# A change to a kernel

A Trainium2 kernel in Tile. Each change is traced through the code before it is run; then its result is given, and at the end why.

## The inputs

From the reference program:

~~~python
D_MODEL = 1024
BATCH = 1
SEQ = 512
DEPTH = 2
GRID_W = 64
CTX_LEN = 256
N_BRANCH = 4
BRANCH_W = 512
HY_CH = 512
HY_ORDER = 2
HY_BANDS = 16
HY_EMB = 1 + 2 * HY_BANDS
HY_FFN = 64
HY_MIN_DECAY = 3.07
HY_MAX_DECAY = 15.35
GA_HEADS = 4
GA_KV = 2
GA_HD = 128
ML_HEADS = 4
ML_HD = 128
ML_CHUNK = 64
ML_GATES = 2 * 2 * ML_HEADS
WA_HEADS = 8
WA_KV = 2
WA_HD = 64
WINDOW = 128
Q_BLOCK = 128
ROPE_BASE = 10000.0
D_FF = 4 * D_MODEL
EPS = 1e-6
NEG_INF = -1e30
HY_COLS = 3 * HY_CH
GA_COLS = (GA_HEADS + 2 * GA_KV) * GA_HD
ML_COLS = 4 * ML_HEADS * ML_HD + ML_GATES
WA_COLS = (WA_HEADS + 2 * WA_KV) * WA_HD
GATE_COLS = N_BRANCH * D_MODEL
N_IN = HY_COLS + GA_COLS + ML_COLS + WA_COLS + GATE_COLS
kernel_name = "hybrid_parallel_gated_diffusion_block"
_first_inputs = setup_inputs
_narrow_inputs = setup_inputs
~~~

The reference program's inputs, by name, type and shape:

~~~text
x: float32 [1, 512, 1024]
c: float32 [1, 1024]
ctx: float32 [1, 256, 1024]
c_ctx: float32 [1024]
w_mod: float32 [2, 1024, 6144]
b_mod: float32 [2, 6144]
ln1_g: float32 [2, 1024]
ln2_g: float32 [2, 1024]
w_in: float32 [2, 1024, 9488]
hy_conv_w: float32 [2, 3, 1536]
hy_conv_b: float32 [2, 1536]
hy_pe_w1: float32 [2, 33, 64]
hy_pe_b1: float32 [2, 64]
hy_freq: float32 [2, 2, 64]
hy_pe_w2: float32 [2, 64, 64]
hy_pe_b2: float32 [2, 64]
hy_pe_w3: float32 [2, 64, 2048]
hy_decay: float32 [2, 2048]
hy_skip: float32 [2, 2, 512]
ga_q_g: float32 [2, 128]
ga_k_g: float32 [2, 128]
ml_conv_w: float32 [2, 3, 1024]
ml_conv_b: float32 [2, 1024]
ml_gate_b: float32 [2, 16]
ml_norm_g: float32 [2, 512]
wa_sink: float32 [2, 8]
w_up: float32 [2, 4, 512, 1024]
w_out: float32 [2, 1024, 1024]
mlp_w1: float32 [2, 1024, 4096]
mlp_b1: float32 [2, 4096]
mlp_w2: float32 [2, 4096, 1024]
mlp_b2: float32 [2, 1024]
final_g: float32 [1024]
~~~

## The kernel

This version passes the check below. Parts that the changes do not touch are left out, as marked.

~~~python
import itertools
import math
from collections import deque
from contextlib import ExitStack
import numpy as np
import concourse.bass as bass
import concourse.tile as tile
from concourse import mybir
from concourse._compat import with_exitstack
F32 = mybir.dt.float32
F32R = mybir.dt.float32r
I32 = mybir.dt.int32
AF = mybir.ActivationFunctionType
ALU = mybir.AluOpType
AX = mybir.AxisListType
PSUM = bass.MemoryType.PSUM
DRAM = bass.MemoryType.DRAM
P = 128
D = 1024
KD = D // P
SEQ = 512
CTX = 256
TOT = SEQ + CTX
DEPTH = 2
EPS = 1e-6
NEG = -1e30
HY0, GA0, ML0, WA0, GT0 = 0, 1536, 2560, 4624, 5392
LAT = (0, SEQ)
CTXS = (SEQ, CTX)
NT, NS = 17, 8
LEAD = 7.0
PACE = {"hy0": 6, "hy1": 6}
WT = {"wa1": 4.0, "wa2": 1.2, "waq": 6.0, "wak": 3.0, "gap": 5.0, "gaq": 2.0, "ga1": 4.0, "ga2": 1.4, "gas": 6.0,
     "mla": 5.0, "mlb": 3.5, "mlc": 1.7, "mld": 4.0, "mlh": 5.0, "ml1": 1.0, "ml2": 5.0, "ml3": 2.5, "hy1": 2.0, "hy2": 1.2, "hy3": 3.5, "hy4": 5.0, "hy5": 3.0,
     "sp1": 3.0, "sp2": 2.5, "sp3": 1.2, "sp4": 0.5, "eager": 1, "hold": 0.5, "lr": 3.0, "ns": 2.5, "nm": 3.0}
MAGIC = 12582912.0
class Unit:
    def __init__(self, lab, body, pre=None, kind=None, end=False, after=0.0):
        self.lab, self.body, self.pre, self.kind, self.end, self.after = lab, body, pre, kind, end, after
        self.loaded = False
VROWS = [
    ("b_mod", 48), ("ln1_g", 8), ("ln2_g", 8), ("hy_conv_w", 36), ("hy_conv_b", 12), ("hy_skip", 8),
    ("ml_conv_w", 24), ("ml_conv_b", 8), ("ml_norm_g", 4), ("mlp_b1", 32), ("mlp_b2", 8),
    ("ga_q_g", 1), ("ga_k_g", 1),
]
def host_constants():
    f8, f4 = np.float64, np.float32
    c = {"ident": np.eye(P, dtype=f4)}
    s = np.arange(P)[:, None]
    rel = np.arange(3 * P)[None, :] - P
    c["mask_w"] = np.where(np.abs(s - rel) <= P, 0.0, NEG).astype(f4)
    pos = np.arange(SEQ)
    row, col = (pos // 64).astype(f4), (pos % 64).astype(f4)
    for nm, hd in (("ga", 128), ("wa", 64)):
        q = hd // 4
        inv = (np.float32(10000.0) ** (-np.arange(q, dtype=f4) / f4(q))).astype(f4)
        cos, sin = np.zeros((P, SEQ), f4), np.zeros((P, SEQ), f4)
        for p in range(P):
            d = p % hd
            ang = ((row if d < hd // 2 else col) * inv[d % q]).astype(f4).astype(f8)
            sg = -1.0 if (d // q) % 2 == 0 else 1.0
            cos[p], sin[p] = np.cos(ang), sg * np.sin(ang)
        c[nm + "_cos"], c[nm + "_sin"] = cos, sin
    for n in (SEQ, CTX):
        N = 2 * n
        bins = np.concatenate([np.arange(n // 2), n - 1 - np.arange(n // 2)])
        tt = np.arange(n // 2)
        phi = 2 * np.pi * ((2 * bins[None, :] + 1) * (2 * tt[:, None] + 1) % (4 * N)) / (4 * N)
        sg = np.where(bins % 2 == 0, 1.0, -1.0)[None, :]
        ap, am = np.cos(phi) + sg * np.sin(phi), np.cos(phi) - sg * np.sin(phi)
        tau = np.concatenate([np.arange(0, n, 2), np.arange(1, n, 2)])
# ... lines 72 to 87 left out
def hybrid_block(ctx: ExitStack, tc: tile.TileContext, I, C, out, dbg=None, stop=None):
    nc = tc.nc
    dbg = dbg or {}
    cp = ctx.enter_context(tc.tile_pool(name="const", bufs=1))
    hp = ctx.enter_context(tc.tile_pool(name="hpool", bufs=1))
    rp = ctx.enter_context(tc.tile_pool(name="raw", bufs=4))
    wp = ctx.enter_context(tc.tile_pool(name="wsplit", bufs=6))
    sp = ctx.enter_context(tc.tile_pool(name="slots", bufs=1))
    tp = ctx.enter_context(tc.tile_pool(name="tiny", bufs=18))
    pp = ctx.enter_context(tc.tile_pool(name="psum", bufs=1, space=PSUM))
    dp = ctx.enter_context(tc.tile_pool(name="scratch", bufs=1, space=DRAM))
    cnt, ph, clk, last, busy = [0], ["pre"], [0.0], [None], [False]
    def uid(s):
        cnt[0] += 1
        return f"{ph[0]}__{s}_{cnt[0]}"
    def slot(dt=F32, name="s"):
        return sp.tile([P, TOT], dt, tag="t", name=uid(name), bufs=NT)
    def big(dt=F32, name="s"):
        return sp.tile([P, 1024], dt, tag="s", name=uid(name), bufs=NS)
    def tiny(w, name="t"):
        return tp.tile([P, w], F32, tag=f"t{w}", name=uid(name))
    def p2():
        return pp.tile([P, 1024], F32, tag="p2", name=uid("p2"), bufs=2)
    def p1():
        return pp.tile([P, 512], F32, tag="p1", name=uid("p1"), bufs=2)
    def pf1():
        return pp.tile([P, 512], F32, tag="m", name=uid("m"), bufs=2)
    def yslot():
        return sp.tile([P, TOT], F32R, tag="y", name=uid("y"), bufs=8)
    def fslot(name):
        return sp.tile([P, TOT], F32, tag="y", name=uid(name), bufs=8)
    def gslot():
        return sp.tile([P, TOT], F32, tag="g", name=uid("g"), bufs=4)
    def acc_tile(segs, filler=False):
        if filler:
            return [(t0, n, pf1()[:, :n]) for t0, n in segs]
        w, t = span(segs), p2()
        return [(w.start, w.stop - w.start, t[:, w])]
    def dram(shape, name):
        return dp.tile(shape, F32, tag=name, name=name)
    def dump(name, ap, dst=None):
        if name in dbg:
            nc.sync.dma_start(dbg[name] if dst is None else dst(dbg[name]), ap)
    def const(name, shape, src=None, dt=F32, eng=None):
        t = cp.tile(shape, dt, tag=name, name=name)
        if src is not None:
            (eng or nc.sync).dma_start(t, src)
        return t
    def ts(o, i, a, b, op0, op1=None, eng=None):
        if op1 is None:
            (eng or nc.vector).tensor_scalar(o, i, a, None, op0)
        else:
            (eng or nc.vector).tensor_scalar(o, i, a, b, op0, op1)
    def tt(o, a, b, op, eng=None):
        (eng or nc.vector).tensor_tensor(o, a, b, op)
    def stt(o, a, s, b, op0, op1):
        nc.vector.scalar_tensor_tensor(o, a, s, b, op0, op1)
    def act(o, i, f, bias=0.0, scale=1.0, accum=None):
        if accum is None:
            nc.scalar.activation(o, i, f, bias=bias, scale=scale)
        else:
            nc.scalar.activation(o, i, f, bias=bias, scale=scale, accum_out=accum)
    def low(H, L, src, heng=None, leng=None):
        if heng is nc.vector:
            nc.vector.tensor_copy(H, src)
        else:
            nc.scalar.copy(H, src)
        tt(L, src, H.bitcast(F32), ALU.subtract, eng=leng)
    def after(ins, prev):
        if prev is not None:
            tc.add_manual_dep(ins.ins, prev.ins.name, mybir.DependencyInfo(
                mybir.DependencyClass.NoSync, mybir.DependencyReason.DATA), reason="order")
    def in_order(ins, cost):
        after(ins, last[0])
        last[0] = ins
        clk[0] += cost
    def mm(ps, a, b, start, stop_, pos=None):
        n = int(np.prod(ps.shape[1:]))
        if a.dtype == F32R:
            cost = n * (0.43e-3 if n >= 256 else 1.7e-3)
        else:
            cost = max(n * 1.7e-3, 0.214)
        if pos is None:
            in_order(nc.tensor.matmul(ps, lhsT=a, rhs=b, start=start, stop=stop_), cost)
        else:
            in_order(nc.tensor.matmul(ps, lhsT=a, rhs=b, start=start, stop=stop_, tile_position=pos),
                     cost * ps.shape[0] / P)
    def mm3(ps, a, b, start, stop_):
        mm(ps, a[0], b[0], start, False)
        mm(ps, a[0], b[1], False, False)
        mm(ps, a[1], b[0], False, stop_)
    def tr(o, i):
        n = i.partition_size() if hasattr(i, "partition_size") else i.shape[0]
        in_order(nc.tensor.transpose(o, i, ident[:n, :n]), 0.109)
    ident = const("ident", [P, P], C["ident"], eng=nc.scalar)
    mask_r = const("mask_r", [P, 3 * P], dt=F32R)
    ident_r = const("ident_r", [P, P], dt=F32R)
    mask_f, mask_b = mask_r[:, 0:P].bitcast(F32), mask_r[:, 2 * P : 3 * P].bitcast(F32)
    nc.vector.tensor_copy(ident_r, ident)
    ones = const("ones", [P, 1])
    nc.vector.memset(ones, 1.0)
# ... lines 189 to 198 left out
    vbase, r0 = {}, 0
    for nm, cnt_ in VROWS:
        vbase[nm] = r0
        r0 += cnt_
    nvrow = r0
    EARLY = 56
    def load_vectors(l):
        vt = cp.tile([P, 256], F32, tag=f"vec{l}", name=f"vec{l}")
        raw = []
        def loads(early, eng):
            if not raw:
                raw.extend([slot(name="vraw"), slot(name="vraw")])
                nc.gpsimd.memset(raw[1][:, :P], 0.0)
            for nm, k in VROWS:
                b = vbase[nm]
                if (b < EARLY) != early:
                    continue
                src = I[nm][l]
                if len(src.shape) == 2:
                    src = src.rearrange("a (r c) -> (a r) c", c=P)
                else:
                    src = src.rearrange("(r c) -> r c", c=P)
                o = 0
                while o < k:
                    m = min(k - o, P - (b + o) % P)
                    ins = eng.dma_start(raw[(b + o) // P][(b + o) % P : (b + o) % P + m, :P], src[o : o + m, :])
                    if not early:
                        after(ins, newest[0])
                    o += m
        def turn(early):
            ps = p1()
            if early:
                tr(ps[:, 0:EARLY], raw[0][0:EARLY, :P])
                nc.vector.tensor_copy(vt[:, 0:EARLY], ps[:, 0:EARLY])
                return
            for j in range(2):
                tr(ps[:, j * P : (j + 1) * P], raw[j][:, :P])
            nc.vector.tensor_copy(vt[:, EARLY:256], ps[:, EARLY:256])
        return vt, loads, turn
    def vcol(vt, nm, i=0):
        b = vbase[nm] + i
        return vt[:, b : b + 1]
    def rawtile():
        return rp.tile([P, 512], F32, tag="raw", name=uid("raw"))
    def whalf():
        return [wp.tile([P, 512], F32R, tag=f"w{x}", name=uid(f"w{x}")).rearrange("p (k n) -> p k n", k=4) for x in "HL"]
    newest = [None]
    def load(src):
        raw = rawtile().rearrange("p (k n) -> p k n", k=4)
        if callable(src):
            src(raw)
        else:
            newest[0] = nc.sync.dma_start(raw, src.rearrange("(k p) n -> p k n", p=P))
        H, L = whalf()
        low(H, L, raw, leng=nc.gpsimd)
        return H, L
    def wcols(src, x):
        return src[512 * x : 512 * x + 512]
    def proj(ps, halves, mov):
        last_ = len(halves) - 1
        for x, half in enumerate(halves):
            if half is None:
                continue
            H, L = half
# ... lines 263 to 269 left out
    def now(g):
        for lat in g:
            clk[0] += lat or 0.0
    def span(segs):
        a = min(s[0] for s in segs)
        b = max(s[0] + s[1] for s in segs)
        return slice(a, b)
    def rsqrt_cols(o, src, n, scale=1.0):
        a, y, t = tiny(8, "ra"), tiny(8, "ry"), tiny(8, "rt")
        A, Y, T = a[:, :n], y[:, :n], t[:, :n]
        ts(A, src, scale, EPS, ALU.mult, ALU.add)
        ts(Y.bitcast(I32), A.bitcast(I32), -0.5, float(0x5F3759DF), ALU.mult, ALU.add)
        ts(A, A, -0.5, None, ALU.mult)
        for i in range(3):
            tt(T, Y, Y, ALU.mult)
            tt(T, T, A, ALU.mult)
            stt(o if i == 2 else Y, T, 1.5, Y, ALU.add, ALU.mult)
    def bcast_cols(ps, cols, n):
        for j in range(n):
            mm(ps[:, j * P : (j + 1) * P], cols[:, j : j + 1].to_broadcast([P, P]), ident, True, True)
# ... lines 290 to 294 left out
    def silu_c():
        act(cc[0:16, 128:256], cc[0:16, :P], AF.Silu)
    def turn_c():
        pcc = p1()
        tr(pcc[:, 0:16], cc[0:16, 128:256])
        nc.vector.tensor_copy(scp[:, :, 0:2], pcc[:, 0:16].rearrange("p (v k) -> p k v", v=2))
# ... lines 301 to 304 left out
    def mod_finish(l, vt, j, ev):
        pm = pf1()
        for b in range(4):
            tr(pm[:, b * P : (b + 1) * P], ev[:, b * P : (b + 1) * P])
        bb = vbase["b_mod"] + 4 * j
        s4 = tiny(8, "s4").rearrange("p (b v) -> p b v", b=4)
        nc.vector.tensor_reduce(s4, pm.rearrange("p (b g v) -> p b v g", b=4, g=4)[:, :, 0:2, :], AX.X, ALU.add)
        tt(modT[l][:, 4 * j : 4 * j + 4, :], s4, vt[:, bb : bb + 4].unsqueeze(2).to_broadcast([P, 4, 2]), ALU.add)
    def mod_block(l, vt, j):
        S = {}
        def pre(b, x):
            def f():
                S[b, x] = rawtile().rearrange("p (k n) -> p k n", k=4)
                c0 = j * 512 + b * P
                nc.sync.dma_start(S[b, x], I["w_mod"][l][512 * x : 512 * x + 512, c0 : c0 + P].rearrange("(k p) n -> p k n", p=P))
            return f
        def body(b, x):
            if x == 0:
                S["ps"] = pf1()
                if b == 0:
                    S["ev"] = gslot()
            ps, rv = S["ps"], S.pop((b, x))
            for g in range(4):
                mm(ps[32 * g : 32 * g + 32, 0:P], scp[:, 4 * x + g, :], rv[:, g, :], x == 0, x == 1, pos=(0, 32 * g))
            if x:
                nc.scalar.copy(S["ev"][:, b * P : (b + 1) * P], ps[:, 0:P])
            return
            yield
        def finish():
            mod_finish(l, vt, j, S["ev"])
            return
            yield
# ... lines 337 to 339 left out
    def mod_scale(l, vt, which, gname):
        t = cp.tile([P, KD, 2], F32, tag=f"msc{l}{which}", name=f"msc{l}_{which}")
        g = vt[:, vbase[gname] : vbase[gname] + KD].unsqueeze(2).to_broadcast([P, KD, 2])
        stt(t, modT[l][:, which * 8 : which * 8 + 8, :], 1.0, g, ALU.add, ALU.mult)
        return t
    def rms_stat(xs, segs, got, by_seg=False):
# ... lines 346 to 359 left out
        ps, pb, r = p1(), p2(), tiny(8, "r")
# ... lines 361 to 368 left out
    def norm_mod(xs, segs, pb, sc, sh, hH, hL):
# ... lines 370 to 372 left out
        def turn(e, ins):
            after(ins, tail.get(e))
            tail[e] = ins
        A, V, G = nc.scalar, nc.vector, nc.gpsimd
        for x in range(2):
            for t0, n in segs:
                q, v = slice(t0, t0 + n), 0 if t0 == 0 else 1
                ks = range(4 * x, 4 * x + 4)
                T = {}
# ... lines 382 to 384 left out
                def first(k):
                    if k % 4 == 3:
                        turn("P", G.tensor_tensor(T[k][:, q], xs[k][:, q], pc[:, q], ALU.mult))
                    else:
                        turn("V", V.scalar_tensor_tensor(T[k][:, q], xs[k][:, q], col(sc, k), pb[:, q], ALU.mult, ALU.mult))
                def second(k):
                    t, H, L = T[k][:, q], hH[:, k, q], hL[:, k, q]
                    if k % 4 == 3:
                        turn("A", A.activation(t, t, AF.Identity, bias=col(sh, k), scale=col(sc, k)))
                        turn("A", A.copy(H, t))
                        turn("P", G.tensor_tensor(L, t, H.bitcast(F32), ALU.subtract))
                    else:
                        turn("A", A.activation(H, t, AF.Identity, bias=col(sh, k)))
                        turn("V", V.scalar_tensor_tensor(L, t, col(sh, k), H.bitcast(F32), ALU.add, ALU.subtract))
# ... lines 399 to 409 left out
    def conv3(u, ps, w0, w1, w2, b):
        cuts = []
        for t0, n, ap in ps:
            cuts += [(t0, n, ap)] if n <= 512 else [(t0, 512, ap[:, :512]), (t0 + 512, n - 512, ap[:, 512:])]
        for t0, n, ap in cuts:
            e = t0 + n
            act(u[:, t0:e], ap, AF.Identity, bias=b, scale=w1)
            stt(u[:, t0 + 1 : e], ap[:, : n - 1], w0, u[:, t0 + 1 : e], ALU.mult, ALU.add)
            stt(u[:, t0 : e - 1], ap[:, 1:], w2, u[:, t0 : e - 1], ALU.mult, ALU.add)
    rs_t, ntn = {}, {}
    def sine(o, src, b, fr, n):
        a, r = fslot(name="sa"), fslot(name="sr")
        A, R = a[0:64, :n], r[0:64, :n]
        ts(A, src, b, fr, ALU.add, ALU.mult)
        ts(R, A, 1.0 / (2 * math.pi), MAGIC, ALU.mult, ALU.add)
        ts(R, R, MAGIC, None, ALU.subtract)
        c1 = 6.28125
        c2 = float(np.float32(2 * math.pi - c1))
        stt(A, R, -c1, A, ALU.mult, ALU.add)
        stt(A, R, -c2, A, ALU.mult, ALU.add)
        ts(A, A, 3.1415925, -3.1415925, ALU.min, ALU.max)
        return nc.scalar.activation(o, A, AF.Sin, bias=0.0, scale=1.0)
# ... lines 432 to 440 left out
        ps = pf1()
# ... lines 442 to 445 left out
        ps = pf1()
# ... lines 447 to 454 left out
    def spectrum_inputs(l, n):
        kt = n // P
        tabs = []
        for nm in ("fc", "fs"):
# ... lines 459 to 465 left out
        def fetch(o, hf):
            dec, w3 = fslot(name="dec"), fslot(name="w3")
            for d in range(2):
                c0 = (o * 2 + d) * 512 + hf * 256
                dst = slice(d * 256, d * 256 + 256)
                nc.sync.dma_start(dec[:, dst], I["hy_decay"][l : l + 1, c0 : c0 + 256].partition_broadcast(P))
                for x in range(2):
                    nc.sync.dma_start(w3[64 * x : 64 * x + 64, dst], I["hy_pe_w3"][l][:, c0 : c0 + 256])
            return dec, w3
        parts = [(o, hf) for o in range(2) for hf in range(2)]
        return tabs, rs, parts, fetch, fetch(*parts[0])
    def filter_spectrum(l, n, inputs):
        kt, nb = n // P, n // 256
        h2, sd = hidden[l, n], spec[l, n]
        tabs, rs, parts, fetch, ahead = inputs
        for i, (o, hf) in enumerate(parts):
# ... lines 482 to 535 left out
            yield WT["sp4"]
    def filters(l, ns):
        for n in ns:
            wait = filter_hidden(l, n, nc.scalar if l == 0 and n == SEQ else nc.sync)
            next(wait)
            yield 0.0
            inputs = spectrum_inputs(l, n)
            yield 9.0
            yield from wait
            yield from filter_spectrum(l, n, inputs)
    def hview(hH, hL):
        return lambda k: (hH[:, k, :], hL[:, k, :])
    def intake(l, specs, mov):
        def weights(col, segs, permute, use):
            w = I["w_in"][l][:, col : col + P]
            return [load((lambda raw, x=x: permute(raw, x)) if permute else wcols(w, x)) for x in range(2)]
# ... lines 552 to 556 left out
        for i, (col, segs, permute, use) in enumerate(specs):
            W = ahead
# ... lines 559 to 564 left out
    def evac(dst, ps, f=None):
        for t0, n, ap in ps:
            (f or nc.scalar.copy)(dst[:, t0 : t0 + n], ap)
    def tokens_major(v, segs):
        dst = p2()
        for t0, n in segs:
            for j in range(t0 // P, (t0 + n) // P):
                tr(dst[:, j * P : (j + 1) * P], v[:, j * P : (j + 1) * P])
        return dst
    def window_branch(l, vt, mov, segs, ymk, late):
# ... lines 575 to 580 left out
        def rope(ps, sg):
            s, sw = slot(name="wr"), slot(name="wsw")
            evac(s, ps)
            if LAT in sg:
                for b in range(8):
                    o = (b ^ 1) * 16
                    nc.sync.dma_start(sw[b * 16 : b * 16 + 16, 0:512], s[o : o + 16, 0:512])
            return s, sw
        def rope2(s, sw, sg):
            q = span(sg)
            if LAT in sg:
                tt(sw[:, 0:512], sw[:, 0:512], sin[:, 0:512], ALU.mult, eng=nc.gpsimd)
                tt(s[:, 0:512], s[:, 0:512], cos[:, 0:512], ALU.mult)
                tt(s[:, 0:512], s[:, 0:512], sw[:, 0:512], ALU.add)
            return s
        half = lambda r: slice(64 * r, 64 * r + 64)
        def stack_q(s, sg):
            q = span(sg)
            X = [slot(F32R, "wqX") for _ in range(2)]
            for r in range(2):
                a, b = half(r), half(1 - r)
                nc.scalar.copy(X[r][a, q], s[a, q])
                tt(X[r][b, q], s[a, q], X[r][a, q].bitcast(F32), ALU.subtract)
            return X
        def stack_k(s):
            HH, L = [slot(F32R, "wkH") for _ in range(2)], slot(F32R, "wkL")
            for r in range(2):
                a, b = half(r), half(1 - r)
                nc.scalar.copy(HH[r][a, :TOT], s[a, :TOT])
                nc.vector.tensor_copy(HH[r][b, :TOT], s[a, :TOT])
                tt(L[a, :TOT], s[a, :TOT], HH[r][a, :TOT].bitcast(F32), ALU.subtract)
            return HH, L
        full = [LAT, CTXS]
        nblk = 6 if CTXS in segs else 4
        K, Q, Y, PY = {}, {}, {}, {}
        def query(j):
            def perm(raw, x):
                for r in range(2):
                    c0 = WA0 + (j + 4 * r) * 64
                    nc.sync.dma_start(raw[:, :, r * 64 : r * 64 + 64],
                                      wcols(I["w_in"][l][:, c0 : c0 + 64], x).rearrange("(k p) n -> p k n", p=P))
            def use(ps):
                Q[j] = rope(ps, segs)
            return 0, segs, perm, use
        def use_k(ps):
            K[0] = rope(ps, full)
# ... lines 627 to 631 left out
        V = slot(name="wV")
        done = nc.vector.tensor_copy(V[:, :TOT], pt[:, :TOT])
# ... lines 634 to 639 left out
        def next_query(j):
            yield from intake(l, [query(j)], mov)
            yield WT["waq"]
            Q[j] = stack_q(rope2(*Q[j], segs), segs)
        def step(j, i, r):
                    X = Q[j][r]
# ... lines 646 to 691 left out
                    PT = slot(name="wpt")
# ... lines 693 to 715 left out
    def global_branch(l, vt, mov, segs, ymk):
# ... lines 717 to 720 left out
        nc.sync.dma_start(cs[:, 512:1024], C["ga_sin"])
        def take(ps, nm, lat=True):
            s, sq, sw = slot(name="gr"), slot(name="gsq"), slot(name="gsw")
            evac(s, ps, lambda d, a: act(d, a, AF.Identity, scale=vcol(vt, nm)))
            if lat:
                for b in range(4):
                    o = (b ^ 1) * 32
                    nc.sync.dma_start(sw[b * 32 : b * 32 + 32, 0:512], s[o : o + 32, 0:512])
            evac(sq, ps, lambda d, a: act(d, a, AF.Square))
            return s, sq, sw
        def prep(s, sq, sw, sg, normed):
# ... lines 732 to 751 left out
            H, L = slot(F32R, "gqH"), slot(F32R, "gqL")
# ... lines 753 to 755 left out
        K, Q, Y = {}, {}, {}
        def key(kv):
            def use_k(ps):
                K[kv] = take(ps, "ga_k_g")
            def use_v(ps):
                V = slot(name="vT")
                evac(V, ps)
                K[kv] += (V,)
            return [(GA0 + 512 + kv * P, full, None, use_k), (GA0 + 768 + kv * P, full, None, use_v)]
        def query(h):
            def use(ps):
                Q[h] = take(ps, "ga_q_g")
            return GA0 + h * P, segs, None, use
        def rows(kv, h):
            yield from intake(l, (key(kv) if kv is not None else []) + [query(h)], mov)
            if kv is not None:
                s, sq, sw, v = K[kv]
                pt = tokens_major(v, full)
                V = slot(name="gV")
                nc.vector.tensor_copy(V[:, :TOT], pt[:, :TOT])
                kH, kL, _ = yield from prep(s, sq, sw, full, True)
                K[kv] = kH, kL, V
            else:
                yield WT["gaq"]
            Q[h] = yield from prep(*Q[h], segs, False)
        def step(h, i):
# ... lines 782 to 802 left out
            PT = big(name="gpt")
# ... lines 804 to 823 left out
    def mlstm_branch(l, vt, mov, segs, ymk):
# ... lines 825 to 828 left out
        raw = rawtile()
        nc.sync.dma_start(raw[:, :128].rearrange("p (k n) -> p k n", k=KD),
                          I["w_in"][l][:, ML0 + 2048 : ML0 + 2064].rearrange("(k p) n -> p k n", p=P))
        W = []
        for x in range(2):
            H, L = (t.rearrange("p k n -> p (k n)") for t in whalf())
# ... lines 835 to 846 left out
        G = slot(name="mG")
        evac(G, pg, lambda d, a: ts(d, a, gb[:, 0:1], None, ALU.add))
        def silu_conv(ps, ci, sg):
            u, o = slot(name="mu"), slot(name="mq")
            conv3(u, ps, vcol(vt, "ml_conv_w", ci), vcol(vt, "ml_conv_w", 8 + ci),
                  vcol(vt, "ml_conv_w", 16 + ci), vcol(vt, "ml_conv_b", ci))
            q = span(sg)
            th = slot(name="mth")
            act(th[:, q], u[:, q], AF.Tanh, scale=0.5)
            stt(o[:, q], th[:, q], 1.0, u[:, q], ALU.add, ALU.mult)
            return o
# ... lines 858 to 860 left out
        S = {}
        def head(h):
            T = {}
            def use(nm, f):
                def g(ps):
                    T[nm] = f(ps)
                return g
            def take_v(ps):
                v = slot(name="vT")
                evac(v, ps)
                return v
# ... lines 872 to 877 left out
            V = big(name="mV")
# ... lines 879 to 883 left out
        def columns():
# ... lines 885 to 898 left out
            B, A, M = slot(name="mB"), slot(name="mA"), slot(name="mM")
# ... lines 900 to 921 left out
            R = big(name="mR")
# ... lines 923 to 941 left out
        def mix(h):
            q, k, Vv = S[h]
            kq = [big(name="kq"), big(name="kq")]
            for j in range(4):
                ps = p1()
                mm(ps, k[:, j * P : (j + 1) * P], q[:, 0:512], True, True)
                yield 0.0
                act(kq[j // 2][:, (j % 2) * 512 : (j % 2) * 512 + 512], ps, AF.Copy, scale=hs / 4)
            kqc = None
            if with_c:
                kqc = slot(name="kqc")
                ps = p1()
                for j in range(2):
                    mm(ps[:, j * 256 : j * 256 + 256], k[:, 512 + j * P : 512 + (j + 1) * P], q[:, 512:TOT], True, True)
                act(kqc[:, 0:512], ps, AF.Copy, scale=hs / 4)
            pk = p1()
# ... lines 958 to 962 left out
            for d in range(2):
                cidx = 32 * d + h
                MB, MD = big(name="MB"), slot(name="MD")
# ... lines 966 to 976 left out
                for j in range(2):
                    mm(pS[:, 0:129], kw[:, j * P : (j + 1) * P], Vv[:, 4 + j, :], j == 0, j == 1)
                nc.scalar.copy(ST[:, 0:129], pS[:, 0:129])
                qs = big(name="qs")
# ... lines 981 to 983 left out
                for j in range(4):
                    o = (j % 2) * 512
                    wt = Wt[j // 2]
                    bias = colA[:, j, cidx : cidx + 1]
                    act(wt[:, o + j * P : o + (j + 1) * P], MD[:, j * P : (j + 1) * P], AF.Exp, bias=bias)
                    lo, hi = (0, j * P) if d else ((j + 1) * P, 512)
                    if hi > lo:
                        act(wt[:, o + lo : o + hi], MB[:, lo:hi], AF.Exp, bias=bias)
                    lo, hi = (0, (j + 1) * P) if d else (j * P, 512)
                    tt(wt[:, o + lo : o + hi], wt[:, o + lo : o + hi], kq[j // 2][:, o + lo : o + hi], ALU.mult)
                yield WT["ml2"]
                pn = p2()
                off = lambda i: (i // 2) * 512 + (i % 2) * 129
                for i in range(4):
                    js = range(i, 4) if d else range(0, i + 1)
                    po = pn[:, off(i) : off(i) + 129]
                    for x, j in enumerate(js):
                        o = (j % 2) * 512 + i * P
                        mm(po, Wt[j // 2][:, o : o + P], Vv[:, j, :], x == 0, False)
                    mm(po, qs[:, i * P : (i + 1) * P], ST[:, 0:129], False, True)
                def finish_h(view4, ecol, base, nt):
                    st = tiny(8, "mst")
# ... lines 1006 to 1009 left out
                    ec = ecol.rearrange("p (a b) o -> p a b o", a=shp[1])
                    stt(dsts, den, -1.0, ec, ALU.mult, ALU.max)
                    tt(dsts, dsts, den, ALU.max)
                    nc.vector.reciprocal(st[:, 4 : 4 + nt], dv)
                    for i in range(nt):
# ... lines 1015 to 1022 left out
                if with_c:
# ... lines 1024 to 1035 left out
                    for i in range(2):
                        js = range(i, 2) if d else range(0, i + 1)
                        for x, j in enumerate(js):
                            mm(pc[:, i * 129 : i * 129 + 129], Wc[:, j * 256 + i * P : j * 256 + (i + 1) * P],
                               Vv[:, 4 + j, :], x == 0, x == len(js) - 1)
                    finish_h(pc[:, 0:258].rearrange("p (a b c) -> p a b c", a=1, c=129),
                             colE[:, 4:6, cidx : cidx + 1], 512, 2)
# ... lines 1043 to 1060 left out
            ymk(h)(None, y, nc.gpsimd)
        yield from pipe([columns(), head(0)])
        yield WT["mlh"]
        for h in range(4):
            yield from pipe([mix(h)] + ([head(h + 1)] if h < 3 else []))
    def hyena_branch(l, vt, mov, segs, ymk, near_end):
        tabs = {}
        for n in (SEQ, CTX) if CTXS in segs else (SEQ,):
# ... lines 1069 to 1071 left out
            tv = []
            for j, nm in enumerate(("ap", "am", "tp", "tm")):
                k = kt if j < 2 else nb
                c = n if j < 2 else n // 2
# ... lines 1076 to 1078 left out
                else:
                    v = t[:, j * 256 : (j + 1) * 256].rearrange("p (k n) -> p k n", k=k)
                nc.sync.dma_start(v, C[f"{nm}{n}"].rearrange("(k p) n -> p k n", p=P))
                tv.append(v)
            tabs[n] = tv
        w = span(segs)
        U = {}
        def inputs(ct):
            U[ct] = [slot(name="hu") for _ in range(3)]
            def spec_(g):
                ci = g * 4 + ct
                return (HY0 + ci * P, segs, None,
                        lambda ps: conv3(U[ct][g], ps, vcol(vt, "hy_conv_w", ci), vcol(vt, "hy_conv_w", 12 + ci),
                                         vcol(vt, "hy_conv_w", 24 + ci), vcol(vt, "hy_conv_b", ci)))
            yield from intake(l, [spec_(g) for g in range(3)], mov)
        def conv(ct, o, t0, n):
            u = U[ct]
            y = u[0]
            kt, nb, half = n // 256, n // P, n // 2
# ... lines 1098 to 1100 left out
            nc.sync.dma_start(kk[:, : nb * 256].rearrange("p (b c) -> p b c", c=P),
                              spec[l, n][o, ct].rearrange("b r p c -> p (b r) c"))
            if ct == 3 and o and t0 == segs[-1][0]:
                near_end()
            pm = slot(name="pm")
# ... lines 1106 to 1115 left out
            X = big(name="X")
            for b2 in range(0, nb, 2):
                px = p1()
                for b in (b2, b2 + 1):
                    for x in range(2):
                        o_ = (b - b2) * 256 + x * P
                        for k in range(kt):
                            mm(px[:, o_ : o_ + P], tv[x][:, k, b * P : (b + 1) * P],
                               f[:, (x * kt + k) * P : (x * kt + k + 1) * P], k == 0, k == kt - 1)
                pv = px.rearrange("p (b x c) -> p b x c", b=2, x=2)
                t1, t2 = slot(name="c1"), slot(name="c2")
                v1, v2 = (t[:, :512].rearrange("p (b x c) -> p b x c", b=2, x=2) for t in (t1, t2))
                for b in range(2):
                    tt(v1[:, b], pv[:, b], kv_[:, b2 + b, 0:1, :].to_broadcast([P, 2, P]), ALU.mult)
                    tt(v2[:, b], pv[:, b], kv_[:, b2 + b, 1:2, :].to_broadcast([P, 2, P]), ALU.mult)
                xv = X[:, b2 * 256 : b2 * 256 + 512].rearrange("p (b x c) -> p b x c", b=2, x=2)
                tt(xv[:, :, 0], v1[:, :, 0], v2[:, :, 1], ALU.subtract, eng=nc.gpsimd)
                tt(xv[:, :, 1], v1[:, :, 1], v2[:, :, 0], ALU.add, eng=nc.gpsimd)
            yield WT["hy3"]
            pi = p1()
            for x in range(2):
                for b in range(nb):
                    mm(pi[:, x * half : (x + 1) * half], X[:, (2 * b + x) * P : (2 * b + x + 1) * P],
                       tv[2 + x][:, b, :], b == 0, b == nb - 1)
            ms, yf = slot(name="ms"), slot(name="yf")
            rs = rs_t[l, n][:, o * 4 + ct : o * 4 + ct + 1]
            act(ms[:, :half], pi[:, half:n], AF.Copy, scale=rs)
            stt(yf[:, 0:half], pi[:, 0:half], rs, ms[:, :half], ALU.mult, ALU.add)
            stt(yf[:, half:n][:, ::-1], pi[:, 0:half], rs, ms[:, :half], ALU.mult, ALU.subtract)
            q = slice(t0, t0 + n)
            stt(yf[:, :n], y[:, q], vcol(vt, "hy_skip", o * 4 + ct), yf[:, :n], ALU.mult, ALU.add)
            tt(y[:, q], yf[:, :n], u[1 + o][:, q], ALU.mult, eng=None if ct == 3 and o else nc.gpsimd)
        def mix(ct):
            for o in range(2):
                yield from pipe([conv(ct, o, t0, n) for t0, n in segs])
                if ct < 3 or o == 0:
                    yield WT["hy4"]
            ymk(ct)(None, U[ct][0], nc.gpsimd if ct < 3 else None)
        yield from inputs(0)
        yield WT["hy5"]
        for ct in range(4):
            yield from pipe([mix(ct)] + ([inputs(ct + 1)] if ct < 3 else []))
    kept = {}
    def ymaker(l, n, segs):
        yd = dram([4, 2, P, TOT], f"yd{l}_{n}")
        w = span(segs)
        def mk(j):
            H, L = slot(F32R, "yH"), slot(F32R, "yL")
            def put(seg=None, src=None, leng=None):
                if src is not None:
                    q = w if seg is None else slice(seg[0], seg[0] + seg[1])
                    src = src[:, w] if seg is None else src[:, : seg[1]]
                    low(H[:, q], L[:, q], src, leng=leng)
                if seg is None and n == 0 and j == 3:
                    kept[l] = [H, L]
                    dump(f"ya{l}", H[:, w].bitcast(F32), lambda d: d[j][:, w])
                elif seg is None:
                    for x, t in enumerate((H, L)):
                        nc.sync.dma_start(yd[j, x][:, w], t[:, w].bitcast(F32))
                    dump(f"y{'abcd'[n]}{l}", H[:, w].bitcast(F32), lambda d: d[j][:, w])
            return put
        return yd, mk
    def gate_units(l, n, m, mov, segs, put, after=0.0):
        W, T = {}, {}
        src = I["w_in"][l][:, GT0 + n * D + m * P : GT0 + n * D + (m + 1) * P]
        def pre(x):
            def f():
                W[x] = load(wcols(src, x))
            return f
        def body(x):
            if x == 0:
                T["ps"] = acc_tile(segs, True)
            yield from proj(T["ps"], [None] * x + [W.pop(x)] + [None] * (1 - x), mov)
            if x:
                put(T["ps"])
        return [Unit(f"gt{l}", body(x), pre(x), "w", end=x == 1, after=after) for x in range(2)]
    def pipe(gens, depth=2):
        it, live, more = iter(gens), [], True
        while True:
            while more and len(live) < depth:
                g = next(it, None)
                if g is None:
                    more = False
                else:
                    live.append([g, clk[0]])
            if not live:
                return
            e = next((e for e in live if e[1] <= clk[0] + 1e-6), None)
            if e is None:
                yield min(e[1] for e in live) - clk[0]
                continue
            try:
                e[1] = next(e[0]) + clk[0]
            except StopIteration:
                live.remove(e)
            yield 0.0
    jobs, side, mods = deque(), deque(), deque()
    cur = [None, 0.0, None]
    def prefetch():
        for q, kind in ((jobs, "w"), (mods, "r")):
            n = 1 if cur[0] is not None and cur[0].kind == kind else 0
            for u in itertools.islice(q, 6):
                if u.pre is None:
                    continue
                if n >= 2 or not u.loaded and u.after > clk[0] + 1e-6:
                    break
                if not u.loaded:
                    ph[0] = u.lab
                    u.pre()
                    u.loaded, u.after = True, clk[0] + (LEAD if kind == "w" else WT["lr"])
                n += 1
    def queues():
        if cur[2] is not None:
            return [cur[2]] if cur[2] else []
        return [q for q in (side, mods, jobs) if q]
    def next_fill():
        if cur[0] is not None:
            return cur[1]
        return min([q[0].after for q in queues()] + [1e9])
    def fill_step():
        mine, t = ph[0], clk[0] + 1e-6
        if cur[0] is None:
            prefetch()
            ph[0] = mine
            q = next((q for q in queues() if q[0].after <= t and (q[0].loaded or not q[0].pre)), None)
            if q is None or q is jobs and cur[2] is None and side and side[0].after <= t + WT["hold"]:
                return False
            cur[0], cur[1] = q.popleft(), 0.0
            cur[2] = None if cur[0].end else q
            prefetch()
        if cur[1] > t:
            ph[0] = mine
            return False
        ph[0] = cur[0].lab
        try:
            cur[1] = next(cur[0].body) + clk[0]
        except StopIteration:
            cur[0] = None
        ph[0] = mine
        return True
    def run(lab, gen, pace=0):
        ready, i = clk[0], 0
        while True:
            if ready <= clk[0] + 1e-6:
                if WT["eager"] and cur[0] is None and cur[2] is None and side and side[0].after <= clk[0]:
                    fill_step()
                ph[0] = lab
                try:
                    ready = next(gen) + clk[0]
                except StopIteration:
                    return
                i += 1
                if pace and i % pace == 0:
                    fill_step()
            elif not fill_step():
                clk[0] = min(ready, max(next_fill(), clk[0] + 0.05))
    def drain():
        while cur[0] is not None or jobs or side or mods:
            if not fill_step():
                clk[0] = max(next_fill(), clk[0] + 0.05)
    def side_steps(lab, g):
        def one(u):
            lat = next(g, None)
            if lat is not None:
                side.appendleft(Unit(lab, None, end=True, after=clk[0] + lat))
                side[0].body = one(side[0])
            return
            yield
        u = Unit(lab, None, end=True)
        u.body = one(u)
        side.append(u)
    def up_weights(l, n, m):
        src = I["w_up"][l, n][:, m * P : (m + 1) * P]
        def perm(raw):
            for r in range(2):
                nc.sync.dma_start(raw[64 * r : 64 * r + 64],
                                  src[256 * r : 256 * r + 256, :].rearrange("(k p) n -> p k n", p=64))
        return load(perm if n == 3 else src)
    def y_load(yd, w, tile_, nt=4):
        ys = []
        for j in range(nt):
            t = [tile_() for _ in range(2)]
            for x in range(2):
                nc.sync.dma_start(t[x][:, w].bitcast(F32), yd[j, x][:, w])
            ys.append(t)
        return ys
    def merge_units(l, n, mov, segs, yd, gd=None, first=False):
        w = span(segs)
        T = {}
        after = clk[0] + 6.0
        def tanh_to(m):
            def put(ps):
                T["g", m] = gslot()
                evac(T["g", m], ps, lambda d, a: act(d, a, AF.Tanh, scale=0.5))
            return put
        def pre(m):
            def f():
                if m == 0:
                    T["y"] = y_load(yd, w, yslot)
                T["w", m] = up_weights(l, n, m)
                if gd is not None:
                    sg = gslot()
                    nc.sync.dma_start(sg[:, w], gd[m][:, w])
                    act(sg[:, w], sg[:, w], AF.Tanh, scale=0.5)
                    T["g", m] = sg
                if not first:
                    T["a", m] = gslot()
                    nc.sync.dma_start(T["a", m][:, w], accd[m][:, w])
            return f
        def body(m):
            pu = acc_tile(segs, True)
            yield from proj(pu, [T.pop(("w", m))], lambda k: T["y"][k])
            sg = T.pop(("g", m))
            for t0, c, ap in pu:
                stt(sg[:, t0 : t0 + c], sg[:, t0 : t0 + c], 1.0, ap, ALU.add, ALU.mult)
            if not first:
                ac = T.pop(("a", m))
                tt(ac[:, w], sg[:, w], ac[:, w], ALU.add, eng=nc.gpsimd)
                sg = ac
            nc.sync.dma_start(accd[m][:, w], sg[:, w])
        us = []
        for m in range(KD):
            if gd is None:
                us += gate_units(l, n, m, mov, segs, tanh_to(m), after)
            us.append(Unit(f"mg{n}x{l}", body(m), pre(m), "w", end=True, after=after))
        return us
    def last_merge(l, n, gd, segs, yd, out_):
# ... lines 1343 to 1345 left out
        yield 0.0
        ys.append(kept[l])
        def part(ps, W, ks):
            for t0, c, ap in ps:
                for a, b in [(t0, c)] if c <= 512 else [(t0, 512), (t0 + 512, c - 512)]:
                    for k in ks:
                        mm3(ap[:, a - t0 : a - t0 + b], (W[0][:, k, :], W[1][:, k, :]),
                            tuple(y[:, a : a + b] for y in ys[k]), k == 0, k == 3)
                    yield 0.0
        head = []
        for m in range(KD):
# ... lines 1357 to 1360 left out
            if m == 0:
                for i in range(2):
                    head.append(acc_tile(segs))
                    yield from part(head[i], Ws[i], range(3))
            if m < 2:
# ... lines 1366 to 1373 left out
            H, L = yslot(), big(F32R, "mL")
            low(H[:, w], L[:, w], ac[:, w])
            out_.append((H, L))
    def residual(x, ps, g, k):
        for t0, n, ap in ps:
            for a, b, v in ((0, SEQ, 0), (SEQ, TOT, 1)):
                a, b = max(a, t0), min(b, t0 + n)
                if a < b:
                    stt(x[:, a:b], ap[:, a - t0 : b - t0], g[:, k, v : v + 1], x[:, a:b], ALU.mult, ALU.add)
    def out_proj(l, mov, segs):
        xs = []
        w = span(segs)
        for k in range(KD):
            x = slot(name="x")
            nc.sync.dma_start(x[:, w], xd[k][:, w])
            W = [load(wcols(I["w_out"][l][:, k * P : (k + 1) * P], h)) for h in range(2)]
            ps = acc_tile(segs)
            now(proj(ps, W, lambda i: mov[i]))
            residual(x, ps, modT[l][:, 16:24, :], k)
            xs.append(x)
            if k == KD - 2:
                prefetch()
                ph[0] = f"out{l}"
        return xs
    def mlp(l, vt, xs, mov, segs, near_end):
# ... lines 1399 to 1403 left out
        def up(c):
            a = []
            for j in range(4):
                f = c * 4 + j
                ps = acc_tile(segs)
                W = [load(wcols(I["mlp_w1"][l][:, f * P : (f + 1) * P], h)) for h in range(2)]
# ... lines 1410 to 1413 left out
                H, L = yslot(), big(F32R, "aL")
                low(H[:, w], L[:, w], q[:, w])
                a.append((H, L))
            return a
        def down(c, a):
            for m in range(KD):
                if c == 7 and m == 6:
                    near_end()
                ps = acc_tile(segs)
                W = load(I["mlp_w2"][l][c * 512 : (c + 1) * 512, m * P : (m + 1) * P])
# ... lines 1424 to 1431 left out
        for c in range(8):
            a = yield from up(c)
            if prev is not None:
                yield from down(c - 1, prev)
            prev = a
# ... lines 1437 to 1444 left out
    for j in range(6):
        t = big(name="xin")
        src = I["x"][0][j * P : (j + 1) * P, :] if j < 4 else I["ctx"][0][(j - 4) * P : (j - 3) * P, :]
        nc.sync.dma_start(t, src)
        toks.append(t)
    vts[0], vloads0, vturn = load_vectors(0)
    vloads0(True, nc.sync)
    fill_step()
    stage = [hp.tile([P, KD * TOT], F32, tag=t, name=uid("stage")).rearrange("p (u n) -> p u n", n=512) for t in ("hH", "hL")]
# ... lines 1454 to 1469 left out
    def turn_x():
        for pr in range(3):
            yield max(0.0, 9.0 + 3.0 * pr - clk[0])
            for half in range(2):
                ps = p2()
                for kk in range(4):
                    k = half * 4 + kk
                    for j in range(2):
                        tr(ps[:, kk * 256 + j * P : kk * 256 + (j + 1) * P], toks[2 * pr + j][:, k * P : (k + 1) * P])
                for kk in range(4):
                    (nc.scalar.copy if kk % 2 else nc.vector.tensor_copy)(
                        xs[half * 4 + kk][:, pr * 256 : pr * 256 + 256], ps[:, kk * 256 : kk * 256 + 256])
    def stat_x():
        yield from turn_x()
        yield from rms_stat(xs, full, pbs, by_seg=True)
    def early_mod():
        turn_c()
        yield max(0.0, 22.0 - clk[0])
        vturn(True)
        for j in range(4):
            yield max(0.0, 23.0 + 5.9 * j - clk[0])
            ps = pf1()
            for k in range(KD):
                g = k % 4
# ... lines 1494 to 1498 left out
    def spill(xs, w):
        for k in range(KD):
            after(nc.sync.dma_start(xd[k][:, w], xs[k][:, w]), newest[0])
    def mod_units(l, js):
        blocks = [mod_block(l, vts[l], j) for j in js]
        us = list(blocks[0][0])
        for a, b in zip(blocks, blocks[1:] + [None]):
            if b is not None:
                us += b[0]
            us.append(a[1])
        return us
    run("mod0", pipe([stat_x(), early_mod()]))
    for l in range(DEPTH):
        segs = full if l < DEPTH - 1 else [LAT]
# ... lines 1513 to 1517 left out
        hH = hp.tile([P, KD, TOT], F32R, tag="hH", name=uid("hH"))
        hL = hp.tile([P, KD, TOT], F32R, tag="hL", name=uid("hL"))
# ... lines 1520 to 1528 left out
        def late():
            spill(xs, w)
            if l == 0:
                vloads0(False, nc.sync)
        gd = {n: dram([KD, P, TOT], f"gate{l}_{n}") for n in (2, 0)}
        def store_to(n, m):
            def put(ps):
                sg = gslot()
                evac(sg, ps)
                nc.sync.dma_start(gd[n][m][:, w], sg[:, w])
            return put
# ... lines 1540 to 1572 left out
        ph[0] = f"out{l}"
# ... lines 1574 to 1578 left out
        hH = hp.tile([P, KD, TOT], F32R, tag="hH", name=uid("hH"))
        hL = hp.tile([P, KD, TOT], F32R, tag="hL", name=uid("hL"))
        run(f"nrm2x{l}", rms_stat(xs, segs, pbs))
        run(f"nrm2x{l}", norm_mod(xs, segs, pbs[-1], sc2, modT[l][:, 24:32, :], hH, hL))
        def next_mods():
            mine = ph[0]
            if l + 1 < DEPTH:
                drain()
                mods.extend(mod_units(l + 1, range(4, 12)))
                prefetch()
            ph[0] = mine
# ... lines 1590 to 1592 left out
    ph[0] = "fin"
# ... lines 1594 to 1604 left out
        ps = p2()
# ... lines 1606 to 1613 left out
_INS = ["x", "c", "ctx", "c_ctx", "w_mod", "b_mod", "ln1_g", "ln2_g", "w_in", "hy_conv_w", "hy_conv_b",
# ... lines 1615 to 1617 left out
def kernel(**inputs):
# ... lines 1619 to 1622 left out
    def add(dst, name, key, a):
        a = np.ascontiguousarray(a)
        arrays[key] = a
        dst[name] = nc.dram_tensor(key, a.shape, mybir.dt.from_np(a.dtype), kind="ExternalInput").ap()
# ... lines 1627 to 1630 left out
    out = nc.dram_tensor("out_0_dram", (1, SEQ, D), F32, kind="ExternalOutput").ap()
# ... lines 1632 to 1636 left out
~~~

## The check

Each version is built for the chip and then run in the instruction-level simulator with its race detector on. The run must end, and the outputs must be finite and agree with the reference within bounds. A version can fail by a data race, a semaphore race, a deadlock, NaN or inf, wrong values, a read of memory that it has not written, or a refusal by the build. The simulator fills memory that was never written with NaN and refuses most reads of bytes that still belong to an earlier tile. Tile gives a tile its slot at its first write; tiles of one tag take their slots in the order in which the code first writes them, while other ready work may be reordered; a deadlock over slots is found when the kernel is built.

## Change 1, to the kernel above

~~~diff
--- before.py
+++ after.py
@@ -32,7 +32,7 @@
 PACE = {"hy0": 6, "hy1": 6}
 WT = {"wa1": 4.0, "wa2": 1.2, "waq": 6.0, "wak": 3.0, "gap": 5.0, "gaq": 2.0, "ga1": 4.0, "ga2": 1.4, "gas": 6.0,
      "mla": 5.0, "mlb": 3.5, "mlc": 1.7, "mld": 4.0, "mlh": 5.0, "ml1": 1.0, "ml2": 5.0, "ml3": 2.5, "hy1": 2.0, "hy2": 1.2, "hy3": 3.5, "hy4": 5.0, "hy5": 3.0,
-     "sp1": 3.0, "sp2": 2.5, "sp3": 1.2, "sp4": 0.5, "eager": 1, "hold": 0.5, "lr": 3.0, "ns": 2.5, "nm": 3.0}
+     "sp1": 3.0, "sp2": 2.5, "sp3": 1.2, "sp4": 0.5, "eager": 1, "hold": 0.5, "lr": 7.0, "wm": 0.45, "wt": 1.5, "ns": 2.5, "nm": 3.0}
 MAGIC = 12582912.0
 class Unit:
     def __init__(self, lab, body, pre=None, kind=None, end=False, after=0.0):
@@ -1268,7 +1268,16 @@
                 if pace and i % pace == 0:
                     fill_step()
             elif not fill_step():
-                clk[0] = min(ready, max(next_fill(), clk[0] + 0.05))
+                until = min(ready, max(next_fill(), clk[0] + 0.05))
+                if until - clk[0] > WT["wt"]:
+                    keep_warm(until - clk[0])
+                clk[0] = max(clk[0], until)
+    def keep_warm(t):
+        mine, ph[0] = ph[0], "warm"
+        ps = pf1()
+        for _ in range(round(t * WT["wm"] / 0.218)):
+            mm(ps[:, :P], ident, ident, True, True)
+        ph[0] = mine
     def drain():
         while cur[0] is not None or jobs or side or mods:
             if not fill_step():
~~~

### Trace

1. Hunks.
   - `WT`: `"lr"` goes from 3.0 to 7.0, and `"wm": 0.45` and `"wt": 1.5` are added. `lr` sets `u.after` for units of kind `"r"` in `prefetch`, whose raw tiles use tag `raw`.
   - `run`: the clock jump is computed as `until`. If it exceeds 1.5, `keep_warm(until - clk[0])` is called, and the clock then becomes `max(clk[0], until)`.
   - `keep_warm`: takes one `pf1()` tile (PSUM tag `m`, `bufs=2`, one 2 KiB bank each) and writes `ps[:, :P]` with `round(t * 0.45 / 0.218)` matmuls of `ident` by `ident`. Nothing reads the tile.

2. Are the new operands legal? `ident` is a `[128,128]` F32 SBUF tile, loaded by `const("ident", ..., C["ident"], ...)` and tracked as a dependency. The output is 128 fp32 columns, 512 bytes, inside one bank. Each matmul has start and stop true, so no partial sum is carried. Legal.

3. Can the count be zero, leaving an unwritten tile? The smallest jump is just over 1.5, and 1.5 × 0.45 / 0.218 = 3.1, so at least 3 matmuls are issued. A jump of 9.0, the first yield of `turn_x`, gives 19. The tile is always written and never read, so no stale or NaN bytes arise.

4. Does the clock run away? `mm` adds `max(128 * 1.7e-3, 0.214)` = 0.2176 per matmul. For t = 3.0 that is 6 matmuls, 1.31, below 3.0. The last line brings the clock to `until`, where it went before. The model time is unchanged by this hunk.

5. Can a warm matmul collide with another engine in a PSUM bank? `pp` holds p2 2 × 2 banks, p1 2 and m 2, which is 8 in all. A warm tile shares its slot only with earlier or later `m` tiles, and Tile orders slot reuse by the release of the earlier tile's accessors. The Trainium skill's PSUM page warns that engines meeting in one bank raise an error and are not arbitrated; here the slot release supplies the wait. No race from this.

6. Does `lr` = 7.0 overfill tag `raw` (`bufs=4`)? `prefetch` stops at `n >= 2`, counting the running unit when its kind matches, so at most two mod raws are held whatever the lead. Two slots remain for `load`, whose raw tile is freed after `low`. The longer lead does not raise the number of mod raws held.

7. Who else holds `m` tiles when `keep_warm` runs? `acc_tile(segs, True)` is `[(t0, n, pf1()[:, :n]) for t0, n in segs]`. In layer 0 `segs = full`, that is `[LAT, CTXS]`, so a gate accumulation holds two `m` tiles: every slot of the tag.

8. How long are they held? `gate_units` makes two units. Body x = 0 sets `T["ps"]` and runs the first half; body x = 1 runs the second half into the same tiles and then calls `put`. Only x = 1 has `end=True`. Between them `cur[0]` is None and `cur[2]` is `jobs`. `cur[2]` keeps other fill units out of the gap, but `keep_warm` does not test `cur` at all. `proj` is partly left out; its printed loop over halves and the two-unit split show that both tiles take matmuls in each unit.

9. What if `keep_warm` runs in that gap? The warm matmul is the first write of a third `m` tile and needs a slot. Both slots belong to the gate tiles, released only after the x = 1 matmuls and the evacuation. `in_order` makes each PE instruction follow `last[0]`, so the x = 1 matmuls follow the warm ones by a manual dependency. The warm matmul waits for a release that waits for matmuls placed after it: a cycle.

10. Can the gap exceed 1.5 with the foreground idle? `fill_step` returns False there when the x = 1 unit has `after > t`. `next_fill` then reports that `after`, and `until` is the smaller of it and `ready`.

11. Run `prefetch` by hand. With no current unit it loads two: units 0 and 1 at time T, both with `after = T + 7`. When unit 0 starts, `n` = 1 for it plus 1 for unit 1, so nothing more is loaded. Unit 2 is loaded after unit 0 ends, unit 3 after unit 1 ends; unit i gets `after` = end(i−2) + 7.

12. Unit length in layer 0: 4 k-tiles × 3 matmuls × 768 columns × 0.43e-3 is about 4.0. With end(0) = 0: unit 1 ends at 4, unit 2 starts at 7 and ends at 11, unit 3 is ready at 11, unit 4 is ready at 18 while unit 3 ends at 15. In a purely idle foreground the 3-unit gaps fall before even units, which for plain gate pairs are the x = 0 units. There no gate tile is open, and the warm tile finds a slot.

13. Does the parity hold elsewhere? If foreground work of length d stretches unit 1, it ends at 4 + d, unit 3 becomes ready at 11 + d, and unit 2 ends at max(8 + d, 11). The gap before unit 3, an x = 1 unit, is min(3, d): above 1.5 for d above 1.5.

14. `merge_units` with `gd is None` also shifts it: each m gives x = 0, x = 1 and one merge unit. With three units per m, even-numbered unit 4 is the x = 1 unit of the second m, and the gap of about 3 falls inside an open accumulation even without stretching. Whether `merge_units` is called this way in layer 0 lies in left-out lines.

15. Is the foreground idle long enough? Branch yields include `waq` 6.0, `hy4` 5.0, `mlh` 5.0 and `ml2` 5.0, and `run` reaches the `elif not fill_step()` branch only when `ready` is later than the clock. `pipe` with depth 2 shortens many of these. The exact coincidence cannot be computed with `proj`, `step` and the calls of `run` left out.

16. Do mod units suffer the same? `mod_block` holds one `pf1` from x = 0 to x = 1, leaving the other slot for warm tiles, which free it after their own matmuls. In layer 1 `segs = [LAT]`, so again one slot is free. Those cases close.

17. Weighing. Operands, values, PSUM banks and the clock hold. The one serious fault is the third `m` tile, written while a layer 0 gate holds both slots, with the PE order chain closing the cycle. It needs one idle jump above 1.5 between an x = 0 and its x = 1 unit; many gate pairs run in layer 0 and the load rule produces gaps of up to 3 there. The forecast is a slot deadlock found at build, with a pass possible if no such jump falls inside a pair.

Verdict before the run: it deadlocks (chance of passing: 40 in 100).

### Result

The version deadlocked.

~~~text
DeadlockException: Deadlock detected!
Tile mg2x0__y_1983_10724 (needed by I-10726, InstDMACopy from kernel.py::1308) is waiting for a slot of tag 'y' of pool 'slots' (bufs=8); all of that tag's slots are held by mg1x0__y_1428_7556, mg1x0__y_1429_7557, mg1x0__y_1430_7560, mg1x0__y_1431_7561, mg1x0__y_1432_7564, mg1x0__y_1433_7565, mg1x0__y_1434_7568, mg1x0__y_1435_7569.
Tile warm__m_1824_9739 (needed by I-9740, InstMatmult from kernel.py::171) is waiting for a slot of tag 'm' of pool 'psum' (bufs=2); all of that tag's slots are held by gt0__m_1803_9661, gt0__m_1804_9662.
Tile gt0__wH_1848_9886 (needed by I-9888, InstTensorCopy from kernel.py::154) is waiting for a slot of tag 'wH' of pool 'wsplit' (bufs=6); all of that tag's slots are held by gt0__wH_1801_9657, hy0__wH_1841_9871, hy0__wH_1844_9877, mg1x0__wH_1821_9733, ml0__wH_1815_9709, ml0__wH_1818_9715.
Tile hy0__raw_1863_10000 (needed by I-10001, InstDMACopy from kernel.py::251) is waiting for a slot of tag 'raw' of pool 'raw' (bufs=4); all of that tag's slots are held by gt0__raw_1847_9884, gt0__raw_1852_9920, hy0__raw_1856_9933, hy0__raw_1859_9939.
If the tiles on a line above must be live at the same time, raise bufs= for their tag or give some of them another tag.
  line 1641, in kernel: with tile.TileContext(nc, schedule_with_timeline_sim=True) as tc:
~~~

## Trying a fix

Steps 7 to 9 found this fault: `warm__m_1824_9739` waits for tag `m`, `bufs=2`, held by `gt0__m_1803_9661` and `gt0__m_1804_9662`, while `in_order` puts the gate's remaining matmuls behind it. The other lines follow from the stalled tensor queue. Warming must wait until `cur[0]` and `cur[2]` are both None.

~~~diff
--- before.py
+++ after.py
@@ -1270,5 +1270,5 @@
             elif not fill_step():
                 until = min(ready, max(next_fill(), clk[0] + 0.05))
-                if until - clk[0] > WT["wt"]:
+                if until - clk[0] > WT["wt"] and cur[0] is None and cur[2] is None:
                     keep_warm(until - clk[0])
                 clk[0] = max(clk[0], until)
~~~

`cur[2]` covers the gap between the halves of a gate, and `cur[0]` covers a body suspended inside `proj` or a merge, so no fill accumulation is open when a warm tile is taken. PSUM stays at eight banks and the clock still reaches `until`. The remaining risk is a side or foreground generator that keeps `m` tiles across a yield in left-out lines; a gate needing two such tiles could already start there, which makes this unlikely. Chance of passing: 83 in 100.

The patched version passed the check.

The run confirms the guard at the one `keep_warm` call; the patched version was not run on a chip. It cures the fault. It gives up warming in every gap inside a fill sequence. "Warming must wait until `cur[0]` and `cur[2]` are both None" is too strict: in layer 1 `segs = [LAT]`, so a gate holds one `m` tile and leaves a slot. The forecast about side generators rests on left-out lines.

## Why change 1 failed

A PSUM tile taken on an idle path needs a slot that can come free without instructions ordered behind its own matmuls. The rule comes from `bufs=2` in `pf1` and the chain in `in_order`, and the message bears it out. Before the change, `cur[2]` kept other fill units out of the gap between a gate's halves, and an idle foreground only moved `clk[0]`; `keep_warm` consulted neither `cur[0]` nor `cur[2]`.

On a chip. The build stops while the instructions are being ordered, so no program exists and nothing reaches a chip.

The trace in hindsight. The forecast was right, by the right cause. Step 9 decided it, with steps 7 and 8 supplying the two held tiles.

Step 3 is false in "A jump of 9.0, the first yield of `turn_x`, gives 19": `pipe` also starts `early_mod`, whose `turn_c` transpose adds 0.109 first, so that jump is at most 8.89, or 18 matmuls.

The result settles the doubt in steps 10 to 15: a jump above 1.5 did fall while a layer 0 gate was open. Step 14 left the `merge_units` call to left-out lines; the printed `gd` covers only branches 2 and 0, and the `mg1x0` weights held beside those of `gt0` in the message make its three-unit pattern likely. Which gap struck is not printed. Step 8 rested partly on the left-out part of `proj`.

The patched version keeps `lr`, `wm`, `wt` and the warming itself, and passes, which agrees with steps 2 to 6: the fault lay in when the tile was taken.

To carry over. When a scheduler's idle path gains a PSUM tile of a shared tag, count the slots held by any accumulation left open across that idle point. Check also whether a forced engine order puts the matmuls that release those slots behind the new ones.
